# A change to a kernel

A Trainium2 kernel in Tile. Each change is traced through the code before it is run; then its result is given, and at the end why.

## The inputs

From the reference program:

~~~python
D_MODEL = 1024
BATCH = 1
SEQ = 1024
DEPTH = 1
CTX_LEN = 256
GRID_W = 64
D_MIX = D_MODEL
DN_HEAD_DIM = 128
DN_WIDTH = D_MIX // 2
DN_HEADS = DN_WIDTH // DN_HEAD_DIM
DN_CHUNK = 64
RG_WIDTH = D_MIX - DN_WIDTH
RG_BLOCKS = 8
RG_BLOCK_DIM = RG_WIDTH // RG_BLOCKS
RG_C = 8.0
CONV_K = 4
CONV_PAD_L = 2
N_GROUPS = 4
EXPERTS_PER_GROUP = 8
N_EXPERTS = N_GROUPS * EXPERTS_PER_GROUP
TOP_K = 2
D_EXPERT = D_MODEL // 4
DEEP_ALPHA = (2 * DEPTH) ** 0.25
DEEP_BETA = (8 * DEPTH) ** -0.25
LN_EPS = 1e-5
NORM_EPS = 1e-6
SPLITS = (3 * DN_WIDTH, 4 * DN_WIDTH, 4 * DN_WIDTH + 2 * DN_HEADS, 4 * DN_WIDTH + 4 * DN_HEADS,
          4 * DN_WIDTH + 4 * DN_HEADS + RG_WIDTH)
D_IN = 4 * DN_WIDTH + 4 * DN_HEADS + 2 * RG_WIDTH
kernel_name = "hybrid_deltanet_rglru_hmoe_dit"
_first_inputs = setup_inputs
_narrow_inputs = setup_inputs
~~~

## The kernel

This version passes the check below. Parts that the changes do not touch are left out, as marked.

~~~python
from contextlib import ExitStack
import numpy as np
import concourse.bass as bass
import concourse.tile as tile
from concourse import mybir
from concourse.masks import make_identity
from concourse._compat import with_exitstack
F32 = mybir.dt.float32
F32R = mybir.dt.float32r
I32 = mybir.dt.int32
AF = mybir.ActivationFunctionType
ALU = mybir.AluOpType
AX = mybir.AxisListType
PSUM = bass.MemoryType.PSUM
DRAM = bass.MemoryType.DRAM
P = 128
D = 1024
KT = D // P
NL = 1024
# ... lines 20 to 28 left out
def plan():
    blocks, runs = [], {}
    for b, pieces in enumerate(SHAPE):
# ... lines 32 to 42 left out
    for r in range(32):
        (base, s1), (base2, n2) = (runs[r] + [[runs[r][0][0] + runs[r][0][1], 0]])[:2]
        assert len(runs[r]) <= 2
        ranks.append((base, s1, base2 - s1 - base, s1 + n2))
    several = [b for b, p in enumerate(blocks) if len(p) > 1]
    assert several == list(range(several[0], len(blocks)))
    only = np.full((4, len(several), 128), 8192, dtype=np.float32)
    for j, b in enumerate(several):
        for i, (r, o, n) in enumerate(blocks[b]):
            only[i, j, o:o + n] = 0
    return blocks, ranks, several[0], np.ascontiguousarray(only.transpose(2, 0, 1).reshape(128, -1))
BLOCKS, RANKS, ONE, ONLY = plan()
NBLK = len(BLOCKS)
GROUPS = (0, 2), (2, 4), (6, 2)
PRI = 200
# ... lines 58 to 62 left out
XB, YH = 3, 12
WDVE, RY = (0, 1, 2, 3), 1
SQA, ORP, ZP, YLP = set(range(6, 8)), set(range(0, 8)), set(range(0, 8)), set(range(4, 8))
# ... lines 66 to 72 stand in the diff
         router_wg, router_bg, router_we, router_be, w_up, w_down, ranks, only, out):
    nc = tc.nc
    cst = ctx.enter_context(tc.tile_pool(name="cst", bufs=1))
    cas = ExitStack()
    ca = cas.enter_context(tc.tile_pool(name="ca", bufs=1))
    psx = [None, None, 0, 0]
    def psum_phase(nm, nj):
        if psx[0]:
            psx[0].close()
        psx[0] = ExitStack()
        psx[1] = psx[0].enter_context(tc.tile_pool(name=f"ps{nm}{nj}", bufs=1, space=PSUM, reuse_waits="tile"))
# ... lines 84 to 86 left out
    hp = hps.enter_context(tc.tile_pool(name="hp", bufs=1, side="right"))
    early = ExitStack()
    sb = early.enter_context(tc.tile_pool(name="early", bufs=1))
    def pm():
        return psx[1].tile([P, 512], F32, name="pm", tag="pm", bufs=psx[2])
# ... lines 92 to 94 left out
    def small(shape, name):
        return little[0].tile(shape, F32, name=name, tag=name, bufs=little[1])
    def rsqrt(o, v, n, add=0.0, kind=""):
# ... lines 98 to 112 left out
    half = cst.tile([P, 4], F32, name="half")
    nc.gpsimd.memset(half, -0.5)
    def rsqrt_pool(o, v, mul, add, kind=""):
# ... lines 116 to 122 left out
        nc.gpsimd.tensor_tensor(o, u, half[:, 0:n], op=ALU.pow)
# ... lines 124 to 127 left out
    def paired(t, t0, n):
        if t0 < 1024:
            v = t[:, 0:NL].rearrange("p (a r c) -> p a r c", r=4, c=64)
            return [v[:, :, 0:4:3, :] if t0 == 0 else v[:, ::-1, 2:0:-1, :]]
        v = t[:, NL:NT].rearrange("p (r c) -> p r c", c=64)
        return [v[:, 0:4:3, :], v[:, 2:0:-1, :]]
    ident = cst.tile([P, P], F32, name="ident")
    make_identity(nc, ident)
    sel32 = ca.tile([P, 32], F32, name="sel32")
    nc.vector.tensor_reduce(sel32, ident.rearrange("p (g r) -> p r g", r=32), axis=AX.X, op=ALU.add)
# ... lines 138 to 140 left out
    nc.sync.dma_start(cc[0:8, :], c[0].rearrange("(k p) -> k p", p=P))
    nc.sync.dma_start(cc[8:16, :], c_ctx.rearrange("(k p) -> k p", p=P))
    xt = {}
# ... lines 144 to 149 stand in the diff
    cT = ca.tile([P, KT, 32], F32, name="cT")
    nc.vector.memset(cT, 0.0)
    nc.vector.tensor_copy(cT[:, :, 0:2], p0[:, 0:16].rearrange("p (s k) -> p k s", s=2))
    w_ada_v = w_ada[0].rearrange("(k p) n -> p k n", p=P)
    ada = []
    def ada_rows(n):
        w = sb.tile([P, KT, 512], F32, name="wada", tag="wada", bufs=2)
        ada.append(nc.sync.dma_start(w, w_ada_v[:, :, n * 512:(n + 1) * 512]))
        if n == 0:
            for t in (8, 9):
                xt[t] = sb.tile([P, D], F32, name="xt", tag="xt", bufs=6)
                nc.sync.dma_start(xt[t], ctx_in[0, (t - 8) * P:(t - 7) * P, :])
        pr = pm()
        for k in range(KT):
            g = k % 4
            nc.tensor.matmul(pr[32 * g:32 * g + 32, :], cT[:, k, :], w[:, k, :], start=k < 4, stop=k >= 4)
        r = sb.tile([P, 512], F32, name="rows", tag="rows", bufs=2)
        nc.vector.tensor_copy(r, pr)
# ... lines 168 to 170 left out
    nc.tensor.transpose(p0[:, 16:64], br, ident[0:48, 0:48])
# ... lines 172 to 189 left out
    GT = (256, 512, 512)
    hhi = [hp.tile([P, KT, n], F32R, name=f"hhi{i}") for i, n in enumerate(GT)]
    hlo = [hp.tile([P, KT, n], F32R, name=f"hlo{i}") for i, n in enumerate(GT)]
# ... lines 193 to 197 left out
    for tiles in ((8, 9), (0, 1), (2, 3), (4, 5), (6, 7)):
        mv = sb.tile([P, 2, 2], F32, name="mv", tag="mv", bufs=3)
        for j in range(2):
            st = sb.tile([P, 2, 6], F32, name="st", tag="st", bufs=3)
# ... lines 202 to 218 left out
    for gi, (tiles, t0) in enumerate((((8, 9), 1024), ((0, 1, 2, 3), 0), ((4, 5, 6, 7), 512))):
# ... lines 220 to 223 left out
        for k in range(KT):
            pt = pm()
# ... lines 226 to 315 left out
    early.close()
    wps = ExitStack()
    wp = wps.enter_context(tc.tile_pool(name="wp", bufs=1, side="right"))
    main = ExitStack()
    sb = main.enter_context(tc.tile_pool(name="main", bufs=1))
    def g5(tag, n=NT, bufs=1):
        return sb.tile([P, n], F32, name=tag, tag=tag, bufs=bufs)
    w_in_v = w_in[0].rearrange("(k p) n -> p k n", p=P)
    unit = [0]
    def split_w(src, kk, n):
        raw = wp.tile([P, kk, n], F32, name="wraw", tag="wraw", bufs=PA["WRB"])
        s = nc.sync.dma_start(raw, src)
        if len(ada) < ADAN:
            ada.append(later(s, lastx if RAWX else ada[3]))
        hi = wp.tile([P, kk, n], F32R, name="whi", tag="whi", bufs=2)
        lo = wp.tile([P, kk, n], F32R, name="wlo", tag="wlo", bufs=2)
        i = unit[0]
        unit[0] += 1
        (nc.vector.tensor_copy if i in PA["HIV"] else nc.scalar.copy)(hi, raw)
        (nc.vector if i in PA["LOV"] else nc.gpsimd).tensor_tensor(lo, raw, hi.bitcast(F32), op=ALU.subtract)
        return hi, lo
# ... lines 337 to 349 stand in the diff
        pr = p.rearrange("p (r l) -> p r l", l=L)
        yr = yy.rearrange("p (r l) -> p r l", l=L)
        if bias is None:
            (nc.vector.tensor_scalar_mul if unit[0] in PA["C1V"] else nc.scalar.mul)(yr, pr, w(2))
        else:
            if unit[0] in PA["C1V"]:
                nc.vector.tensor_scalar(yr, pr, w(2), bias, op0=ALU.mult, op1=ALU.add)
            else:
                nc.scalar.activation(yr, pr, AF.Identity, bias=bias, scale=w(2))
        for j in (1, 0, 3):
            s = j - 2
            if s < 0:
                yo, xi = yr[:, :, -s:L], pr[:, :, 0:L + s]
            else:
                yo, xi = yr[:, :, 0:L - s], pr[:, :, s:L]
            nc.vector.scalar_tensor_tensor(yo, xi, w(j), yo, op0=ALU.mult, op1=ALU.add)
    def act_paired(dst, src, t0, n, func):
        d = paired(dst, t0, n)
        if t0 < 1024:
            nc.scalar.activation(d[0], src.rearrange("p (a b c) -> p a b c", b=2, c=64), func)
        else:
            for i in range(2):
                nc.scalar.activation(d[i], src[:, i * P:(i + 1) * P].rearrange("p (b c) -> p b c", c=64), func)
    dsc = ctx.enter_context(tc.tile_pool(name="dsc", bufs=1, space=DRAM))
# ... lines 374 to 395 left out
    done = set()
# ... lines 397 to 404 left out
        while name not in done:
            advance()
    tiles = {}
    def prep_a(h):
        kT = tiles[h, "k"]
        pss = pm()
        sq = g5("t5", bufs=2)
# ... lines 412 to 418 left out
        def tok(src, name):
            dst = g5("t5", bufs=2)
            for m0, m1 in ((0, 4), (4, 8), (8, 10)):
                pt = pm()
# ... lines 423 to 444 left out
        for d in range(2):
# ... lines 446 to 451 left out
            s_ = b if d else inu
# ... lines 453 to 475 left out
        if PA["PSS"]:
            pss = pm()
        sq = g5("t5", bufs=2)
# ... lines 479 to 505 left out
    def prep_b(h, At, bn0, inu):
# ... lines 507 to 542 left out
        ys = []
        for d in range(2):
            py = pm()
# ... lines 546 to 591 left out
    def ada_late():
        for n in range(8):
            pr = pj()
# ... lines 595 to 638 left out
        for gi, src in enumerate((rg_wa, rg_wi)):
# ... lines 640 to 689 left out
    def rg_out(j):
# ... lines 691 to 705 left out
        done.add(f"Y{j}")
        nc.sync.dma_start(yd[:, j, :], y)
    def z_gate(h):
        b_ = PA["ZB"][h]
        need(dict(q="A3", v="A3", a="B2", s="B3")[b_])
        zT = dict(q=lambda: g5("qT", NL), v=lambda: g5("vT")[:, 0:NL], a=lambda: g5("A", bufs=2)[:, 0:NL], s=lambda: g5("s4", NL, 2))[b_]()
# ... lines 712 to 715 left out
    side = ada_late()
    rest_ = [dict(x=rg, z=z_gate, g=rg_out)[c_[0]](int(c_[1])) for c_ in PA["ORD"].split()]
    nu_ = 0
    for w in [head(h) for h in range(4)] + rest_:
        for _ in w:
            nu_ += 1
            for _ in range(PA["ADV2"] if "B2" in done else PA["ADV1"]):
                advance()
            if nu_ > PA["A0"]:
                for _ in range(PA["PER"]):
# ... lines 726 to 731 stand in the diff
    cas.close()
    psx[0].close()
# ... lines 734 to 739 stand in the diff
    wo = ctx.enter_context(tc.tile_pool(name="wo", bufs=1, reuse_waits="tile"))
    fin = ExitStack()
    sb = fin.enter_context(tc.tile_pool(name="fin", bufs=1))
    def iota(name, w, pattern, base, cm, shape=None):
# ... lines 744 to 757 left out
    NONE = float(4 * NL)
    valw = rc.tile([P, 2, 2, 8], F32, name="valw")
    vi = rc.tile([P, 16], I32, name="vi")
    nc.gpsimd.iota(vi, pattern=[[0, 2], [-P, 8]], base=P * 7 - 4 * NL, channel_multiplier=1)
    nc.gpsimd.tensor_copy(valw[:, 0].rearrange("p k s -> p (k s)"), vi)
    rbias = rc.tile([P, 36], F32, name="rbias")
# ... lines 764 to 767 left out
    onl = rc.tile([P, 4, NBLK - ONE], F32, name="onl")
    nc.scalar.dma_start(onl, only.rearrange("p (i b) -> p i b", i=4))
    nc.gpsimd.tensor_scalar(onl, onl, NONE, None, op0=ALU.add)
    p1 = [ps.tile([P, 2, 2, P], F32, name=f"p1_{i}") for i in range(2)]
    p2 = ps.tile([P, 4, P], F32, name="p2")
    p3 = [ps.tile([P, 4, P], F32, name=f"p3_{d}") for d in range(2)]
    more = [ps, 0]
    def pf(use=None):
        if use == 2:
            return more[0].tile([P, 512], F32, name="pu", tag="pu", bufs=1 if more[0] is ps else 2)
        more[1] += 1
        i = more[1] % 2 if use is None else use
        return pfp.tile([P, 512], F32, name="pf", tag=f"pf{i}")
    def fetch(p, context=False):
        slot = 2 - p if context else p % 3
        w = 512 if context else 768
        t = sc.tile([P, 4, w], F32, name=f"st{slot}", tag=f"st{slot}")
        for h in range(4):
            nc.sync.dma_start(t[:, h, :], (spillc if context else spill)[h][:, p, :])
        return t
    def bcast(src, name):
# ... lines 789 to 799 stand in the diff
    def prepare():
        g1 = sb.tile([P, D], F32, name="g1", tag="h2", bufs=B_H2)
        nc.sync.dma_start(g1, md[:, 0:D].to_broadcast([P, D]))
        for i, k in enumerate((4, 5, 6, 7, 0, 1, 2, 3)):
            raw = sb.tile([P, D], F32, name="wor", tag="x1", bufs=XB)
            nc.sync.dma_start(raw, w_out[0, k * P:(k + 1) * P, :])
# ... lines 806 to 813 stand in the diff
        w["r"] = sb.tile([P, KT, 36], F32, name="wr")
        nc.sync.dma_start(w["r"][:, :, 0:4], router_wg[0].rearrange("(k p) g -> p k g", p=P))
        nc.sync.dma_start(w["r"][:, :, 4:36], router_we[0].rearrange("(k p) e -> p k e", p=P))
# ... lines 817 to 822 left out
        shb = sb.tile([P, KT, P], F32, name="shb", tag="hT", bufs=B_HT)
        nc.vector.tensor_copy(shb, mod2[:, 0, :, None].to_broadcast([P, KT, P]))
        yield 2
        pt = pf(2)
        for k in range(KT):
            nc.tensor.matmul(pt[:, 64:100], shb[:, k, :], w["r"][:, k, :], start=k == 0, stop=k == KT - 1)
        nc.vector.tensor_tensor(rbias, rbias, pt[:, 64:100], op=ALU.add)
        nc.vector.tensor_tensor(w["r"], w["r"], mod2[:, 1, :, None].to_broadcast([P, KT, 36]), op=ALU.mult)
    onw = cst.tile([P, 1], F32, name="onw")
# ... lines 832 to 843 stand in the diff
            nc.vector.scalar_tensor_tensor(x1[:, cs], x1[:, cs], a, pw, op0=ALU.mult, op1=ALU.add, **more_)
    def rest():
        for p in range(7, -1, -1):
            ts_ = slice(p * P, (p + 1) * P)
            yr = sb.tile([P, 4, P], F32, name="yr", tag="z", bufs=B_Z)
            nc.sync.dma_start(yr, yd[:, :, ts_])
            x1 = sb.tile([P, D], F32, name="x1", tag="x1", bufs=XB)
            for b in range(2):
                c0 = 64 * (p if (p + b) % 2 == 0 else 15 - p)
                nc.sync.dma_start(x1[64 * b:64 * b + 64, :], x[0, c0:c0 + 64, :])
            yh = sb.tile([P, 4, P], F32R, name="yh", tag="yh", bufs=B_Y)
            yl = sb.tile([P, 4, P], F32R, name="yl", tag="yl", bufs=B_Y)
            nc.scalar.copy(yh, yr)
            nc.gpsimd.tensor_tensor(yl, yr, yh.bitcast(F32), op=ALU.subtract)
            yield 2
            yield from project(yh, yl, 1, x1, ALPHA)
            nc.scalar.dma_start(xd[ts_, :], x1)
            yield RY
    def finish(p):
        ts_ = slice(p * P, (p + 1) * P)
        yh = sb.tile([P, 4, P], F32R, name="yh", tag="yh", bufs=B_Y)
        yl = sb.tile([P, 4, P], F32R, name="yl", tag="yl", bufs=B_Y)
        z = sb.tile([P, 4, P], F32, name="z", tag="z", bufs=B_Z)
        nc.sync.dma_start(z, zd[:, :, ts_])
        x1 = sb.tile([P, D], F32, name="x1", tag="x1", bufs=XB)
        nc.sync.dma_start(x1, xd[ts_, :])
        o = o_[p]
        sq = sb.tile([P, 4, P], F32, name="sq", tag="sq", bufs=B_SQ)
# ... lines 872 to 875 left out
        else:
            nc.scalar.activation(sq, o, AF.Square)
            nc.vector.tensor_reduce(ms, sq, axis=AX.X, op=ALU.add)
# ... lines 879 to 881 left out
        pt = pf(1)
        for h in range(4):
            nc.tensor.transpose(pt[:, h * P:(h + 1) * P], o[:, h, :], ident)
        if p in ZP:
            nc.scalar.activation(sq, pt.rearrange("p (h f) -> p h f", f=P), AF.Identity, scale=onw)
            nc.gpsimd.tensor_tensor(z, z, sq, op=ALU.mult)
        else:
            nc.vector.scalar_tensor_tensor(z, pt.rearrange("p (h f) -> p h f", f=P), onw, z, op0=ALU.mult, op1=ALU.mult)
        nc.scalar.copy(yh, z)
        (nc.gpsimd if p in YLP else nc.vector).tensor_tensor(yl, z, yh.bitcast(F32), op=ALU.subtract)
        yield 2
        sums = small([P, 3], "sums")
        yield from project(yh, yl, 0, x1, 1.0, sums)
        h2 = sb.tile([P, D], F32, name="h2", tag="h2", bufs=B_H2)
        nm = small([P, 1], "nmx")
        nc.gpsimd.tensor_scalar(nm, sums[:, 0:1], sums[:, 1:2], -1.0 / D, op0=ALU.add, op1=ALU.mult)
# ... lines 898 to 905 stand in the diff
        rs = stds(x1, nm, h2, ALPHA * ALPHA * LN_EPS, "h")
        nb = small([P, 1], "nb2")
        nc.gpsimd.tensor_tensor(nb, nm, rs, op=ALU.mult)
        nc.scalar.activation(h2, x1, AF.Identity, bias=nb, scale=rs)
        nc.scalar.dma_start(h2d[ts_, :], h2)
        normed.add(p)
        yield YH
        hT = sb.tile([P, KT, P], F32, name="hT", tag="hT", bufs=B_HT)
        for b in range(2):
            pt = pf(2)
            for k in range(4):
                nc.tensor.transpose(pt[:, k * P:(k + 1) * P], h2[:, (4 * b + k) * P:(4 * b + k + 1) * P], ident)
            nc.scalar.copy(hT[:, 4 * b:4 * b + 4, :], pt.rearrange("p (k f) -> p k f", f=P))
            yield 1
        pr = pf(2)
        for k in range(KT):
# ... lines 922 to 928 stand in the diff
        nc.scalar.activation(t, v, AF.Square, bias=nm, accum_out=var)
        rsqrt_pool(rs, var, 1.0 / D, eps, kind)
        return rs
# ... lines 932 to 939 stand in the diff
                    with tc.high_priority(a[2]):
                        a[1] = clock[0] + (next(a[0]) or 1)
                except StopIteration:
                    active.remove(a)
    S = [None] * 4
    st = {}
    for q in ((1, 0), (1, 1), (0, 0), (0, 1), (0, 2)):
        st[q] = fetch(q[1], q[0])
        if q == (1, 1):
            start(prepare())
            tick()
    def scan_step(step):
        first, last = step == 0, step == 19
        lat = step >= 4
        t = step - 4 if lat else step
# ... lines 955 to 957 left out
        s_ = st[not lat, p]
        hf = [slice(64 * ((t + d) % 2), 64 * ((t + d) % 2) + 64) for d in range(2)]
        ab = t % 2
        part = lambda h, name, c0, n=64: s_[:, h, OFF[name] + c0:OFF[name] + c0 + n]
# ... lines 962 to 989 left out
        for i, hh in enumerate(pairs):
# ... lines 991 to 996 left out
            if lat:
                for j, h in enumerate(hh):
                    nc.scalar.mul(vn[:, h, :], p1[i][:, j, 1, :], scol[:, h, 0, ab, m:m + 1])
            yield
        if not last:
            for i, hh in enumerate(pairs):
# ... lines 1003 to 1015 left out
        if lat:
            for i, hh in enumerate(pairs):
                for j, h in enumerate(hh):
                    for d in range(2):
# ... lines 1020 to 1041 stand in the diff
        return rt.tile(shape, dt, name=name, tag=name, bufs=bufs)
    O = T_([P, 2, 8, 4, 8], "O")
    Of = O.rearrange("p k m g e -> p k m (g e)")
    OO = T_([P, 8, 32], "OO")
    pos = T_([P, 8, 32], "pos")
    load = T_([P, 32], "load")
    first, places = [], []
# ... lines 1049 to 1055 stand in the diff
        V.tensor_reduce(mx, v, axis=AX.X, op=ALU.max)
        k = T_([P, nt, n], name + "k")
        V.tensor_tensor(k, v, mx[:, :, None].to_broadcast([P, nt, n]), op=ALU.is_ge)
        V.tensor_tensor(k, k, down8[:, None, 0:n].to_broadcast([P, nt, n]), op=ALU.mult)
        km = T_([P, nt], name + "km")
        V.tensor_reduce(km, k, axis=AX.X, op=ALU.max)
        V.tensor_tensor(k, k, km[:, :, None].to_broadcast([P, nt, n]), op=ALU.is_equal)
        return k, mx
    def choose(s0, n):
        ss = slice(s0, s0 + n)
        G, E4 = lgt[:, 256 + 4 * s0:256 + 4 * (s0 + n)].rearrange("p (m g) -> p m g", g=4), lgt[:, 32 * s0:32 * (s0 + n)].rearrange("p (m e) -> p m e", e=8)
        o1_, m1_ = first_max(E4, 8, 4 * n, "a")
        og, gmx = first_max(G, 4, n, "g")
        yield
        e2 = T_([P, 4 * n, 8], "e2")
        V.scalar_tensor_tensor(e2, o1_, -1e30, E4, op0=ALU.mult, op1=ALU.add)
        o2_, m2_ = first_max(e2, 8, 4 * n, "b")
        yield
        for k, o in enumerate((o1_, o2_)):
            V.tensor_tensor(O[:, k, ss], og[:, :, :, None].to_broadcast([P, n, 4, 8]), o.rearrange("p (m g) e -> p m g e", g=4), op=ALU.mult)
        V.tensor_tensor(OO[:, ss], Of[:, 0, ss], Of[:, 1, ss], op=ALU.add)
        dg = T_([P, n, 4], "dg")
        V.tensor_tensor(dg, G, gmx[:, :, None].to_broadcast([P, n, 4]), op=ALU.subtract)
        nc.scalar.activation(dg, dg, AF.Exp)
        ex = T_([P, n, 4], "ex")
        e1 = T_([P, n], "e1")
        V.tensor_tensor(ex, m2_.rearrange("p (m g) -> p m g", g=4), m1_.rearrange("p (m g) -> p m g", g=4), op=ALU.subtract)
        V.tensor_tensor(ex, ex, og, op=ALU.mult)
        V.tensor_reduce(e1, ex, axis=AX.X, op=ALU.add)
        nc.scalar.activation(e1, e1, AF.Exp)
        yield
        pg = T_([P, n], "pg")
        V.tensor_reduce(pg, dg, axis=AX.X, op=ALU.add)
        V.scalar_tensor_tensor(pg, e1, 1.0, pg, op0=ALU.add, op1=ALU.mult)
# ... lines 1090 to 1095 stand in the diff
        kcol = T_([32, 1], "kcol")
        kd_ = T_([32, 32], "kd_")
# ... lines 1098 to 1114 stand in the diff
    def split(slot, n, name, s0, T_=T_, ge=None):
        ge = T_([P, 2, n, 32], name + "ge") if ge is None else ge
        sk, ski, hii = T_([P, 2, n], name + "sk"), T_([P, 2, n], name + "ski", I32), T_([P, 2, n], name + "hii", I32)
        slo, shi = T_([P, 2, n], name + "slo"), T_([P, 2, n], name + "shi")
        V.tensor_tensor(ge, slot[:, None].to_broadcast([P, 2, n, 32]), Of[:, :, s0:s0 + n], op=ALU.mult)
        V.tensor_reduce(sk, ge, axis=AX.X, op=ALU.add)
        V.tensor_copy(ski, sk)
        V.tensor_scalar(hii, ski, 7, None, op0=ALU.arith_shift_right)
        V.tensor_copy(shi, hii)
        V.tensor_scalar(ski, ski, 127, None, op0=ALU.bitwise_and)
        V.tensor_copy(slo, ski)
        return slo, shi
    def slots(s0, n):
        slot, ge = T_([P, n, 32], "slot"), T_([P, n, 32], "sge")
        p_ = pos[:, s0:s0 + n]
        V.tensor_tensor(ge, p_, bc(kv[:, 1, :], n), op=ALU.is_ge)
        V.tensor_tensor(slot, p_, bc(kv[:, 0, :], n), op=ALU.add)
        V.tensor_tensor(ge, ge, bc(kv[:, 2, :], n), op=ALU.mult)
        V.tensor_tensor(slot, slot, ge, op=ALU.add)
        V.tensor_tensor(ge, p_, bc(kv[:, 3, :], n), op=ALU.is_ge)
# ... lines 1135 to 1141 stand in the diff
        for k in range(2):
            V.tensor_tensor(alo[:, k], io128[:, None, :].to_broadcast([P, n, P]), slo[:, k, :, None].to_broadcast([P, n, P]), op=ALU.is_equal)
        for j in range(2):
            V.tensor_tensor(bv[:, :, :, j, :], bh, valw[:, j, :, s0:s0 + n, None].to_broadcast([P, 2, n, NBLK]), op=ALU.mult)
        return alo, bv
    def table(alo, bv, n, o, start, stop):
        m = 2 * bv.shape[-1]
        for k in range(2):
            for s in range(n):
# ... lines 1151 to 1181 stand in the diff
        pc = before(s0, n)
        yield
# ... lines 1184 to 1216 stand in the diff
    for i, b in enumerate(ORDER):
# ... lines 1218 to 1250 stand in the diff
    for a in xgs:
# ... lines 1252 to 1257 stand in the diff
        if len(pieces) == 1:
            return pieces
        k = 64 if all(o % 64 == 0 and n % 64 == 0 for _, o, n in pieces) else 32
        return [(r, i, k) for r, o, n in pieces for i in range(o, o + n, k)]
    class Block:
        def __init__(self, b, pieces, cols, to, weights):
            self.xg, self.pieces, self.cols, self.to, self.weights = xgs[b % 3], pieces, cols, to, weights
            self.used = max(o + n for _, o, n in pieces)
        def gather(self):
            return nc.gpsimd.indirect_dma_start(out=self.xg, out_offset=None, in_=h2d, in_offset=bass.IndirectOffsetOnAxis(ap=self.cols, axis=0),
                                         bounds_check=NL - 1, oob_is_err=False)
        def transpose(self):
            u = self.used
            self.xT = sb.tile([P, KT, P], F32, name="xT", tag="xT", bufs=2)
            for q in range(2):
                pt = pf()
                for k in range(4):
                    nc.tensor.transpose(pt[:, k * P:k * P + u], self.xg[0:u, (4 * q + k) * P:(4 * q + k + 1) * P], ident[0:u, 0:u])
                for k in range(4):
                    i = 4 * q + k
                    if k < 2:
# ... lines 1279 to 1290 stand in the diff
        def turn(self):
            u = self.used
            pt = pf()
            for f in range(2):
                nc.tensor.transpose(pt[:, f * P:f * P + u], self.hid[0:u, f * P:(f + 1) * P], ident[0:u, 0:u])
            self.hT = sb.tile([P, 2, P], F32, name="hT", tag="hT", bufs=2)
# ... lines 1297 to 1316 stand in the diff
            b = ORDER[i]
            to = [rows_to[:, j, b - ONE:b - ONE + 1] for j in range(4)] if b >= ONE else [ri[:, b:b + 1]]
            blocks.append(Block(i, BLOCKS[b], ri[:, b:b + 1], to, wslot[:, b:b + 1]))
            blocks[i].got = blocks[i].gather()
    for i in range(3):
        make(i)
    ahead(-1, -1, after=blocks[2].got)
    blocks[0].transpose()
    for i in range(NBLK + 1):
        if i < NBLK:
            blocks[i].up(W)
            ahead(i, i - 2)
        if i > 0:
            blocks[i - 1].down(Wd)
            ahead(min(i, NBLK - 1), i - 1)
        if i + 1 < NBLK:
            blocks[i + 1].transpose()
            make(i + 3)
        if i < NBLK:
            blocks[i].turn()
    osm = sb.tile([P, D], F32, name="osm", tag="xg1")
    used = [0]
    def O_(shape, name, dt=F32):
# ... lines 1340 to 1347 left out
    V.tensor_scalar(ov, ov, 0.0, 127.0, op0=ALU.max, op1=ALU.add)
    V.tensor_copy(ovi, ov)
    V.tensor_scalar(ovi, ovi, 7, None, op0=ALU.arith_shift_right)
# ... lines 1351 to 1354 left out
    V.tensor_tensor(ov, oin, ov, op=ALU.subtract)
# ... lines 1356 to 1360 left out
    V.tensor_tensor(oslot, pos, bc(ov, 8), op=ALU.add)
    V.scalar_tensor_tensor(oslot, oge, BIG, oslot, op0=ALU.mult, op1=ALU.add)
# ... lines 1363 to 1366 left out
    with tc.For_i(0, nov, 1):
        jn = O_([P, 1], "jn")
        V.tensor_scalar_add(jn, jb, float(NBLK))
        bv = O_([P, 2, 8, 2], "obv")
# ... lines 1371 to 1373 left out
        pt = psm.tile([P, 512], F32, name="ptab", tag="ptab")
        for k in range(2):
            alo = sb.tile([P, 8, P], F32, name="xT", tag="xT", bufs=2)
            V.tensor_tensor(alo, io128[:, None, :].to_broadcast([P, 8, P]), oslo[:, k, :, None].to_broadcast([P, 8, P]), op=ALU.is_equal)
            for s in range(8):
                nc.tensor.matmul(pt[:, 0:2], alo[:, s, :], bv[:, k, s, :], start=k == s == 0, stop=k == 1 and s == 7)
        ori, ow = rows_of(pt, 1, "ob")
# ... lines 1381 to 1383 left out
        V.tensor_reduce(ef, le, axis=AX.X, op=ALU.add)
        ei = O_([1, 1], "ei", I32)
        V.tensor_copy(ei, ef)
        V.tensor_scalar_add(jb, jb, 1.0)
        e = nc.sync.value_load(ei[0:1, 0:1], min_val=0, max_val=31)
# ... lines 1389 to 1409 stand in the diff
        ts, two = (t0, t0 + 1), slice(t0, t0 + 2)
# ... lines 1411 to 1417 stand in the diff
                nc.vector.tensor_scalar_mul(var, var, 1.0 / D)
                nc.vector.tensor_scalar_mul(mean, nm, -1.0)
            else:
# ... lines 1421 to 1424 left out
        for t in ts:
            nc.vector.scalar_tensor_tensor(xs[t], xs[t], mv[:, t, 0:1], lg1, op0=ALU.subtract, op1=ALU.mult)
# ... lines 1427 to 1430 left out
        for t in ts:
            x_ = xs[t]
# ... lines 1433 to 1447 left out
_OUTS = [((1, 1024, 1024), 'float32')]
def kernel(**inputs):
# ... lines 1450 to 1456 left out
    for name, a in {**{n: inputs[n] for n in _INS}, **packed, **_CONSTS}.items():
        a = np.ascontiguousarray(a)
        arrays[f"in_{name}_dram"] = a
        args.append(nc.dram_tensor(f"in_{name}_dram", a.shape, _mybir.dt.from_np(a.dtype), kind="ExternalInput").ap())
    for i, (shape, dtype) in enumerate(_OUTS):
        dt = _mybir.dt.from_np(np.dtype(dtype))
        args.append(nc.dram_tensor(f"out_{i}_dram", shape, dt, kind="ExternalOutput").ap())
# ... lines 1464 to 1466 left out
    got = tuple(r.results[0][f"out_{i}_dram"] for i in range(len(_OUTS)))
    return got[0]
~~~

## The check

Each version is built for the chip and then run in the instruction-level simulator with its race detector on. The run must end, and the outputs must be finite and agree with the reference within bounds. A version can fail by a data race, a semaphore race, a deadlock, NaN or inf, wrong values, a read of memory that it has not written, or a refusal by the build. The simulator fills memory that was never written with NaN and refuses most reads of bytes that still belong to an earlier tile. Tile gives a tile its slot at its first write; tiles of one tag take their slots in the order in which the code first writes them, while other ready work may be reordered; a deadlock over slots is found when the kernel is built. The race detector takes semaphore waits and drains, with what follows from them, as order. Queue order serves between TensorE's matmuls and transposes, except in the row-tile case below; on another engine it does not order a compute instruction's write after an earlier compute instruction's read, whatever the distance. It also counts as data races, when nothing orders them, two engines on one PSUM bank and 32-partition quadrant, reads included; two matmuls from different row tiles of one tiling mode into one bank and quadrant; and two Pool instructions in which different Q7 cores both read or both write the same 16 partitions, the cores being counted from each operand's start partition. A wait on an engine's compute instruction covers its earlier compute instructions. Most reads of SBUF or PSUM bytes last written under another tensor's name are refused, padding included.

## Change 1, to the kernel above

~~~diff
--- before.py
+++ after.py
@@ -66,7 +66,7 @@
 YB = 3
 DEPTH = 2
 PA = {'ORD': 'x0 z1 x1 g0 z2 z0 x2 x3 g1 g2 g3 z3', 'ZB': 'qvsa', 'ADV1': 1, 'ADV2': 2, 'PER': 1, 'A0': 0, 'SQB': 1, 'GELU': 0, 'GSTG': 1, 'PM': (4, 4), 'HIV': (3, 8, 10, 14, 17, 20, 23), 'LOV': (2, 4, 21), 'C1V': (0, 1, 3, 4, 5, 14, 15, 19, 23), 'PSS': 0, 'TOK': (('kt', 4), ('v', 4)), 'EMV': 0, 'RGV': 0, 'CVB': 3, 'WRB': 3, 'HO': 'kvq', 'SQP': 0, 'YMA': 0}
-RING = 6, 6
+UNITS = 18
 @with_exitstack
 def hybrid_block(ctx, tc, x, c, ctx_in, c_ctx, w_ada, b_ada, w_in, conv_qkv_w, dn_a_log, dn_dt_bias, dn_onorm_w,
          rg_conv_w, rg_conv_b, rg_wa, rg_ba, rg_wi, rg_bi, rg_lambda, w_out, ln_g, ln_b,
@@ -144,6 +144,9 @@
     def later(s, after):
         tc.add_manual_dep(s.ins, after.ins.name, mybir.DependencyInfo(mybir.DependencyClass.Sync, mybir.DependencyReason.SCHED_ONLY), reason="needed sooner")
         return s
+    def fill(n, after, bank):
+        for _ in range(n):
+            later(nc.tensor.matmul(bank[:, 0:P], ident, ident, start=True, stop=True), after)
     nc.scalar.activation(cc, cc, AF.Silu)
     p0 = pm()
     nc.tensor.transpose(p0[:, 0:16], cc, ident[0:16, 0:16])
@@ -337,13 +340,14 @@
     def mm3(o, lh, ll, rh, rl, start, stop):
         nc.tensor.matmul(o, lh, rh, start=start, stop=False)
         nc.tensor.matmul(o, lh, rl, start=False, stop=False)
-        nc.tensor.matmul(o, ll, rh, start=False, stop=stop)
+        return nc.tensor.matmul(o, ll, rh, start=False, stop=stop)
+    end = []
     def proj_cm(col, ctx_too):
         hi, lo = split_w(w_in_v[:, :, col:col + P], KT, P)
         for gi, t0, n in ((0, 1024, 256), (1, 0, 512), (2, 512, 512))[0 if ctx_too else 1:]:
             p = pj()
             for k in range(KT):
-                mm3(p[:, :n], hi[:, k, :], lo[:, k, :], hhi[gi][:, k, :], hlo[gi][:, k, :], k == 0, k == KT - 1)
+                end[:] = [mm3(p[:, :n], hi[:, k, :], lo[:, k, :], hhi[gi][:, k, :], hlo[gi][:, k, :], k == 0, k == KT - 1)]
             yield p[:, :n], t0, n
     def conv(yy, p, t0, w, bias):
         L = 64 if t0 < 1024 else 256
@@ -726,6 +730,7 @@
                     next(side, None)
     for _ in side:
         pass
+    fill(24, end[0], pm())
     main.close()
     wps.close()
     hps.close()
@@ -734,6 +739,7 @@
     ALPHA = 2.0 ** 0.25
     pfp = ctx.enter_context(tc.tile_pool(name="pf", bufs=1, space=PSUM, reuse_waits="tile"))
     rc = ctx.enter_context(tc.tile_pool(name="rc", bufs=1))
+    rt = ctx.enter_context(tc.tile_pool(name="rt", bufs=1, side="right", reuse_waits="tile"))
     scs, pss = ExitStack(), ExitStack()
     sc = scs.enter_context(tc.tile_pool(name="scan", bufs=1, side="right"))
     ps = pss.enter_context(tc.tile_pool(name="pscan", bufs=1, space=PSUM, reuse_waits="tile"))
@@ -789,11 +795,11 @@
         t = sb.tile([P, D], F32, name=name)
         nc.sync.dma_start(t, src.to_broadcast([P, D]))
         return t
-    whi = [wo.tile([P, KT, 512], F32R, name=f"whi{n}", tag=f"w{2 + n}") for n in range(2)]
-    wlo = [[wo.tile([P, 4, 512], F32R, name=f"wlo{n}{q}", tag=f"d{2 + 2 * n + q}") for q in range(2)] for n in range(2)]
+    whi = [[wo.tile([P, 4, 512], F32R, name=f"whi{n}{q}", tag=f"u{n if q else 10 + n}") for q in range(2)] for n in range(2)]
+    wlo = [[wo.tile([P, 4, 512], F32R, name=f"wlo{n}{q}", tag=f"u{2 + n if q else (12, 17)[n]}") for q in range(2)] for n in range(2)]
     lgt = rc.tile([P, 288], F32, name="lgt")
     h2d = dsc.tile([NL, D], F32, name="h2d", tag="h2d")
-    acc = [dsc.tile([NL, 512], F32, name=f"acc{q}", tag=f"acc{q}") for q in range(2)]
+    acc = dsc.tile([NL, D], F32, name="acc", tag="acc")
     xd = dsc.tile([NL, D], F32, name="xd", tag="xd")
     mod2 = rc.tile([P, 2, KT], F32, name="mod2")
     w = {}
@@ -806,8 +812,8 @@
             (nc.vector if i in WDVE else nc.gpsimd).tensor_tensor(raw, raw, g1, op=ALU.mult)
             for n in range(2):
                 cs = slice(n * 512, (n + 1) * 512)
-                nc.scalar.copy(whi[n][:, k, :], raw[:, cs])
-                nc.gpsimd.tensor_tensor(wlo[n][k // 4][:, k % 4, :], raw[:, cs], whi[n][:, k, :].bitcast(F32), op=ALU.subtract)
+                nc.scalar.copy(whi[n][k // 4][:, k % 4, :], raw[:, cs])
+                nc.gpsimd.tensor_tensor(wlo[n][k // 4][:, k % 4, :], raw[:, cs], whi[n][k // 4][:, k % 4, :].bitcast(F32), op=ALU.subtract)
             if i == 3:
                 start(rest())
             yield 3 if i < 4 else 8
@@ -832,12 +838,13 @@
     nc.sync.dma_start(onw, dn_onorm_w[0].rearrange("(p o) -> p o", o=1))
     o_ = {}
     normed, through = set(), set()
+    seen = []
     def project(yh, yl, half, x1, a, sums=None):
         for n in range(2):
             cs = slice(n * 512, (n + 1) * 512)
             pw = pf(n if half else 0)
             for k in range(4):
-                mm3(pw, yh[:, k, :], yl[:, k, :], whi[n][:, 4 * half + k, :], wlo[n][half][:, k, :], k == 0, k == 3)
+                end[:] = [mm3(pw, yh[:, k, :], yl[:, k, :], whi[n][half][:, k, :], wlo[n][half][:, k, :], k == 0, k == 3)]
                 if k % 2:
                     yield 1
             more_ = dict(accum_out=sums[:, n:n + 1]) if sums is not None else {}
@@ -898,8 +905,7 @@
         rs = stds(x1, nm, h2, LN_EPS, "x")
         nc.vector.scalar_tensor_tensor(x1, x1, nm, w["lg"], op0=ALU.add, op1=ALU.mult)
         nc.vector.scalar_tensor_tensor(x1, x1, rs, w["lb"], op0=ALU.mult, op1=ALU.add, accum_out=sums[:, 2:3])
-        for q in range(2):
-            nc.scalar.dma_start(acc[q][ts_, :], x1[:, q * 512:(q + 1) * 512])
+        nc.scalar.dma_start(acc[ts_, :], x1)
         yield 2
         nm = small([P, 1], "nmh")
         nc.gpsimd.tensor_scalar(nm, sums[:, 2:3], -1.0 / D, None, op0=ALU.mult)
@@ -922,7 +928,7 @@
             nc.tensor.matmul(pr[:, 0:36], hT[:, k, :], w["r"][:, k, :], start=k == 0, stop=k == KT - 1)
         s_ = 7 - p
         nc.vector.tensor_tensor(lgt[:, 32 * s_:32 * s_ + 32], pr[:, 4:36], rbias[:, 4:36], op=ALU.add)
-        nc.vector.tensor_tensor(lgt[:, 256 + 4 * s_:260 + 4 * s_], pr[:, 0:4], rbias[:, 0:4], op=ALU.add)
+        seen[:] = [nc.vector.tensor_tensor(lgt[:, 256 + 4 * s_:260 + 4 * s_], pr[:, 0:4], rbias[:, 0:4], op=ALU.add)]
         through.add(p)
     def stds(v, nm, t, eps, kind):
         var, rs = small([P, 1], "var" + kind), small([P, 1], "rs2" + kind)
@@ -932,8 +938,13 @@
     active, clock = [], [0]
     def start(g, before=0):
         active.append([g, clock[0], before])
+    routes = []
     def tick():
         clock[0] += 1
+        for r in list(routes):
+            if r[0] in through and (r[1] is ps or more[0] is not ps):
+                routes.remove(r)
+                start(r[2]())
         for a in list(active):
             if a[1] <= clock[0]:
                 try:
@@ -1020,22 +1031,6 @@
                         nc.tensor.matmul(p2[hf[d], h, :], part(h, "p", 64 * d)[hf[d]], vn[hf[d], h, :], start=True, stop=True)
                 nc.vector.tensor_tensor(o_[p][:, 2 * i:2 * i + 2, :], p2[:, 2 * i:2 * i + 2, :], o_[p][:, 2 * i:2 * i + 2, :], op=ALU.add)
                 yield
-    for step in range(20):
-        t = step - 4
-        for _ in scan_step(step):
-            tick()
-        if 1 <= t <= 5:
-            st[0, t + 2] = fetch(t + 2)
-        elif 8 <= t <= 12:
-            st[0, 12 - t] = fetch(12 - t)
-        if t >= 8:
-            start(finish(15 - t), PRI if t >= 14 else 0)
-    scs.close()
-    pss.close()
-    psm = ctx.enter_context(tc.tile_pool(name="psm", bufs=1, space=PSUM, reuse_waits="tile"))
-    rt = ctx.enter_context(tc.tile_pool(name="rt", bufs=1, side="right", reuse_waits="tile"))
-    me = ctx.enter_context(tc.tile_pool(name="me", bufs=1, side="right", reuse_waits="tile"))
-    more[0] = psm
     V = nc.vector
     BIG = float(1 << 20)
     def T_(shape, name, dt=F32, bufs=1):
@@ -1049,7 +1044,6 @@
     nE = T_([P, 32], "nE")
     kv = T_([P, 4, 32], "kv")
     permi = T_([1, 32], "permi", I32)
-    ptab = psm.tile([P, 512], F32, name="ptab", tag="ptab")
     bc = lambda a, n: a[:, None, :].to_broadcast([P, n, 32])
     def first_max(v, n, nt, name):
         mx = T_([P, nt], name + "mx")
@@ -1090,6 +1084,8 @@
         V.reciprocal(pg, pg)
         V.tensor_copy(valw[:, 1, 0, ss], pg)
         V.tensor_tensor(valw[:, 1, 1, ss], pg, e1, op=ALU.mult)
+    def bank():
+        return pf(2) if more[0] is ps else psm.tile([P, 512], F32, name="py", tag="py", bufs=3)
     def rank(load):
         key = T_([P, 32], "key")
         V.scalar_tensor_tensor(key, load, 32.0, iodn, op0=ALU.mult, op1=ALU.add)
@@ -1098,17 +1094,15 @@
         V.tensor_tensor(kd_, key[0:32, :], ident[0:32, 0:32], op=ALU.mult)
         V.tensor_reduce(kcol, kd_, axis=AX.X, op=ALU.add)
         V.tensor_scalar(kd_, key[0:32, :], kcol, None, op0=ALU.is_lt)
-        pk = psm.tile([P, 512], F32, name="py", tag="py", bufs=3)
+        pk = bank()
         nc.tensor.matmul(pk[:, 0:32], on128[0:32, :], kd_, start=True, stop=True)
-        yield
         rt_ = T_([32, 32], "rt_")
         V.tensor_scalar(rt_, pk[0:32, 0:32], iocol[0:32, :], None, op0=ALU.is_equal)
         re = T_([32, 32], "re")
         V.transpose(re, rt_)
         nc.tensor.matmul(pk[0:1, 256:288], iocol[0:32, :], re, start=True, stop=True)
         V.tensor_copy(permi, pk[0:1, 256:288])
-        yield
-        krt = T_([32, 4, 32], "krt")
+        krt = T_([P, 4, 32], "bk")[0:32]
         V.tensor_tensor(krt, rt_[:, None, :].to_broadcast([32, 4, 32]), kr[:, :, None].to_broadcast([32, 4, 32]), op=ALU.mult)
         nc.tensor.matmul(pk[:, 64:192], on128[0:32, :], krt, start=True, stop=True)
         V.tensor_copy(kv, pk[:, 64:192].rearrange("p (i e) -> p i e", e=32))
@@ -1135,7 +1129,7 @@
         V.scalar_tensor_tensor(slot, ge, BIG, slot, op0=ALU.mult, op1=ALU.add)
         slo, shi = split(slot, n, "m", s0)
         if not places:
-            places.append(wo.tile([P, 2, 8, P], F32, name="places", tag="d5"))
+            places.append(wo.tile([P, 2, 8, P], F32, name="places", tag="u17"))
         alo = places[0][:, :, s0:s0 + n, :]
         bh, bv = T_([P, 2, n, NBLK], "bh"), T_([P, 2, n, 2, NBLK], "bv")
         V.tensor_tensor(bh, io128[:, None, None, 0:NBLK].to_broadcast([P, 2, n, NBLK]), shi[:, :, :, None].to_broadcast([P, 2, n, NBLK]), op=ALU.is_equal)
@@ -1151,31 +1145,34 @@
                 nc.tensor.matmul(o[:, 0:m], alo[:, k, s, :], bv[:, k, s], start=start and k == s == 0, stop=stop and k == 1 and s == n - 1)
     def rows_of(pt, n, name):
         ri, w = T_([P, n], name + "ri", I32), T_([P, n], name + "w")
-        V.tensor_scalar(ri, pt[:, 0:n], NONE, None, op0=ALU.add)
+        got = V.tensor_scalar(ri, pt[:, 0:n], NONE, None, op0=ALU.add)
         V.tensor_copy(w, pt[:, n:2 * n])
+        if n == NBLK:
+            fill(26, got, psm.tile([P, 512], F32, name="py", tag="py", bufs=3))
         return ri, w
     def before(s0, n):
         Z = T_([P, n + 1, 32], "Z")
         V.memset(Z[:, 0, :], 0.0)
         for m in range(n):
             V.tensor_tensor(Z[:, m + 1, :], Z[:, m, :], OO[:, s0 + m], op=ALU.add)
-        pc = psm.tile([P, 512], F32, name="py", tag="py", bufs=3)
+        pc = bank()
         nc.tensor.matmul(pc[:, 0:32 * n + 32], on128, Z, start=True, stop=False)
         nc.tensor.matmul(pc[:, 0:32 * n], lts, OO[:, s0:s0 + n], start=False, stop=True)
         return pc
     def counted(s0, n, pc):
         V.tensor_tensor(pos[:, s0:s0 + n, :], pc[:, 0:32 * n].rearrange("p (m e) -> p m e", e=32), bc(load, n), op=ALU.add)
-        V.tensor_tensor(nE if s0 + n == 8 else load, pc[:, 32 * n:32 * n + 32], load, op=ALU.add)
+        return V.tensor_tensor(nE if s0 + n == 8 else load, pc[:, 32 * n:32 * n + 32], load, op=ALU.add)
     def route_first():
         s0, n = GROUPS[0]
-        yield from choose(s0, n)
-        pc = before(s0, n)
-        yield
+        for _ in choose(s0, n):
+            yield
         with tc.high_priority(300):
+            pc = before(s0, n)
             V.tensor_copy(load, pc[:, 32 * n:32 * n + 32])
-            yield from rank(load)
-        V.tensor_copy(pos[:, 0:n, :], pc[:, 0:32 * n].rearrange("p (m e) -> p m e", e=32))
-        ahead(-1, -1, 2)
+            V.tensor_copy(pos[:, 0:n, :], pc[:, 0:32 * n].rearrange("p (m e) -> p m e", e=32))
+            rank(load)
+        known.append(True)
+        ahead(-1, -1)
     def route_mid():
         s0, n = GROUPS[1]
         yield from choose(s0, n)
@@ -1184,33 +1181,40 @@
         counted(s0, n, pc)
         while 0 not in normed:
             yield
+        fill(10, end[0], psm.tile([P, 512], F32, name="py", tag="py", bufs=3))
         for s0, n in GROUPS[0:2]:
             table(*slots(s0, n), n, ptab, s0 == 0, False)
             yield
     def route_last():
         s0, n = GROUPS[2]
+        fill(18, seen[0], psm.tile([P, 512], F32, name="py", tag="py", bufs=3))
         for _ in choose(s0, n):
             pass
-        counted(s0, n, before(s0, n))
+        got = counted(s0, n, before(s0, n))
+        fill(14, got, psm.tile([P, 512], F32, name="py", tag="py", bufs=3))
         table(*slots(s0, n), n, ptab, False, True)
-    sb_moe = []
-    def place(tag, shape, i, last):
-        pool = me if i < 2 else wo if i <= last else sb_moe[0]
-        return pool.tile(shape, F32, name=f"{tag}{i}", tag=f"{tag}{i}")
+    sb_moe = {}
+    known = []
+    def pool_of(i):
+        return (wo if i < 4 else sb_moe.get("me") if i < 10 else (wo if "me" in sb_moe else None) if i < 13
+                else sb_moe.get("moe") if i < 17 else sb_moe.get("routed"))
+    def place(i, shape):
+        return pool_of(i).tile(shape, F32, name=f"u{i}", tag=f"u{i}")
     loads = []
     def behind(s, after):
         for o in ([after] if after is not None else []) + loads[-DEPTH:][:1] * (len(loads) >= DEPTH):
             tc.add_manual_dep(s.ins, o.ins.name, mybir.DependencyInfo(mybir.DependencyClass.Sync, mybir.DependencyReason.SCHED_ONLY), reason="needed sooner")
         loads.append(s)
-    def load_w(e, i, after=None):
-        w = place("w", [P, KT, 512], i, 3)
-        sl = bass.ds(e, 1)
-        src = w_up[sl].rearrange("o p (k f) -> p (o k) f", k=KT)
-        for q in range(2):
-            behind(nc.sync.dma_start(w[:, 4 * q:4 * q + 4, :], src[:, 4 * q:4 * q + 4, :]), None if q else after)
-        return w
-    def load_d(e, i, after=None):
-        w = place("d", [P, 2, D], i, 5)
+    def load_w(e, places, after=None):
+        ws = []
+        src = w_up[bass.ds(e, 1)].rearrange("o p (k f) -> p (o k) f", k=KT)
+        for q, i in enumerate(places):
+            w = place(i, [P, 4, 512])
+            behind(nc.sync.dma_start(w, src[:, 4 * q:4 * q + 4, :]), None if q else after)
+            ws.append(w)
+        return ws
+    def load_d(e, places, after=None):
+        w = place(places[0], [P, 2, D])
         behind(nc.sync.dma_start(w, w_down[bass.ds(e, 1)].rearrange("o p (k f) -> p (o k) f", k=2)), after)
         return w
     uses = {}
@@ -1218,33 +1222,52 @@
         for r, _, _ in BLOCKS[b]:
             uses.setdefault(r, []).append(i)
     regs, W, Wd = {}, {}, {}
-    free = [list(range(n)) for n in RING]
+    free = list(range(UNITS))
     held = [{}, {}]
-    def ahead(done, done_d, most=32, after=None):
-        for h, f, k in zip(held, free, (done, done_d)):
+    def ahead(done, done_d, after=None):
+        for h, k in zip(held, (done, done_d)):
             for r in sorted(h, key=lambda r: uses[r][-1]):
                 if uses[r][-1] <= k:
-                    f.append(h.pop(r))
-        for r in list(uses)[:most]:
-            for ws, h, f, load, last in ((W, held[0], free[0], load_w, 3), (Wd, held[1], free[1], load_d, 5)):
-                if r not in ws and f and (sb_moe or f[0] <= last):
+                    free.extend(h.pop(r))
+        if not known:
+            return
+        for r in uses:
+            for ws, h, load, n in ((W, held[0], load_w, 2), (Wd, held[1], load_d, 1)):
+                if r not in ws:
+                    if len(free) < n or any(pool_of(i) is None for i in free[:n]):
+                        return
                     if r not in regs:
                         regs[r] = nc.sync.value_load(permi[0:1, r:r + 1], min_val=0, max_val=31)
-                    h[r] = f.pop(0)
+                    h[r] = free[:n]
+                    del free[:n]
                     ws[r] = load(regs[r], h[r], after)
-    parts_ = [route_first, route_mid]
-    while active:
-        for (s0, n), go in zip(GROUPS, list(parts_)):
-            if go and 8 - s0 - n in through:
-                parts_[GROUPS.index((s0, n))] = None
-                start(go())
+    routes[:] = [(8 - sum(GROUPS[0]), ps, route_first), (8 - sum(GROUPS[1]), None, route_mid)]
+    for step in range(20):
+        t = step - 4
+        for _ in scan_step(step):
+            tick()
+        if 1 <= t <= 5:
+            st[0, t + 2] = fetch(t + 2)
+        elif 8 <= t <= 12:
+            st[0, 12 - t] = fetch(12 - t)
+        if t >= 8:
+            start(finish(15 - t), PRI if t >= 14 else 0)
+    scs.close()
+    pss.close()
+    psm = ctx.enter_context(tc.tile_pool(name="psm", bufs=1, space=PSUM, reuse_waits="tile"))
+    me = ctx.enter_context(tc.tile_pool(name="me", bufs=1, side="right", reuse_waits="tile"))
+    more[0] = psm
+    ptab = psm.tile([P, 512], F32, name="ptab", tag="ptab")
+    sb_moe["me"] = me
+    ahead(-1, -1)
+    while active or routes:
         tick()
     fin.close()
     more[0] = None
     little[:] = cst, 2
     sb = ctx.enter_context(tc.tile_pool(name="moe", bufs=1, reuse_waits="tile"))
-    sb_moe.append(sb)
-    ahead(-1, -1, 4)
+    sb_moe["moe"] = sb
+    ahead(-1, -1)
     gt2 = sb.tile([P, D], F32, name="gt2", tag="gt2")
     nc.scalar.dma_start(gt2, md[:, 3072:4096].to_broadcast([P, D]))
     xgs = [sb.tile([P, D], F32, name=f"xg{i}", tag=f"xg{i}") for i in range(3)]
@@ -1252,6 +1275,7 @@
         nc.gpsimd.memset(a, 0.0)
     route_last()
     ri, wslot = rows_of(ptab, NBLK, "tb")
+    sb_moe["routed"] = wo
     rows_to = T_([P, 4, NBLK - ONE], "rows_to", I32)
     V.tensor_tensor(rows_to, ptab[:, None, ONE:NBLK].to_broadcast([P, 4, NBLK - ONE]), onl, op=ALU.add)
     def parts(pieces):
@@ -1279,12 +1303,20 @@
                         nc.scalar.activation(self.xT[:, i, 0:u], pt[:, k * P:k * P + u], AF.Identity, bias=mod2[:, 0, i:i + 1], scale=mod2[:, 1, i:i + 1])
                     else:
                         nc.vector.tensor_scalar(self.xT[:, i, 0:u], pt[:, k * P:k * P + u], mod2[:, 1, i:i + 1], mod2[:, 0, i:i + 1], op0=ALU.mult, op1=ALU.add)
+        def in_turn(self):
+            last = []
+            def turn(m):
+                if last and len(self.pieces) > 1:
+                    later(m, last[0])
+                last[:] = [m]
+            return turn
         def up(self, ws):
             u = self.used
             pu = psm.tile([P, 512], F32, name="pu", tag="pu", bufs=2)
+            turn = self.in_turn()
             for k in range(KT):
                 for r, o, n in parts(self.pieces):
-                    nc.tensor.matmul(pu[o:o + n, :], self.xT[:, k, o:o + n], ws[r][:, k, :], start=k == 0, stop=k == KT - 1)
+                    turn(nc.tensor.matmul(pu[o:o + n, :], self.xT[:, k, o:o + n], ws[r][k // 4][:, k % 4, :], start=k == 0, stop=k == KT - 1))
             self.hid = sb.tile([P, 256], F32, name="hid", tag="hid", bufs=2)
             nc.scalar.activation(self.hid[0:u], pu[0:u, 0:256], AF.Silu)
             nc.vector.tensor_tensor(self.hid[0:u], self.hid[0:u], pu[0:u, 256:512], op=ALU.mult)
@@ -1297,20 +1329,18 @@
             nc.scalar.copy(self.hT[:, :, 0:u], pt[:, 0:256].rearrange("p (f t) -> p f t", t=P)[:, :, 0:u])
         def down(self, ws):
             u = self.used
-            ys = []
+            turn = self.in_turn()
+            y = sb.tile([P, D], F32, name="y", tag="y", bufs=YB)
             for q in range(2):
-                y = sb.tile([P, 512], F32, name="y", tag="y", bufs=2 * YB)
-                ys.append(y)
                 qs = slice(q * 512, (q + 1) * 512)
                 py = psm.tile([P, 512], F32, name="py", tag="py", bufs=3)
                 for f in range(2):
                     for r, o, n in parts(self.pieces):
-                        nc.tensor.matmul(py[o:o + n, :], self.hT[:, f, o:o + n], ws[r][:, f, qs], start=f == 0, stop=f == 1)
-                nc.vector.scalar_tensor_tensor(y[0:u], py[0:u, :], self.weights[0:u], gt2[0:u, qs], op0=ALU.mult, op1=ALU.mult)
+                        turn(nc.tensor.matmul(py[o:o + n, :], self.hT[:, f, o:o + n], ws[r][:, f, qs], start=f == 0, stop=f == 1))
+                nc.vector.scalar_tensor_tensor(y[0:u, qs], py[0:u, :], self.weights[0:u], gt2[0:u, qs], op0=ALU.mult, op1=ALU.mult)
             for (r, o, n), to in zip(self.pieces, self.to):
-                for q, y in enumerate(ys):
-                    nc.gpsimd.indirect_dma_start(out=acc[q], out_offset=bass.IndirectOffsetOnAxis(ap=to[0:o + n], axis=0), in_=y[0:o + n], in_offset=None,
-                                                 bounds_check=NL - 1, oob_is_err=False, compute_op=ALU.add)
+                nc.gpsimd.indirect_dma_start(out=acc, out_offset=bass.IndirectOffsetOnAxis(ap=to[0:o + n], axis=0), in_=y[0:o + n], in_offset=None,
+                                             bounds_check=NL - 1, oob_is_err=False, compute_op=ALU.add)
     blocks = []
     def make(i):
         if i < NBLK:
@@ -1389,21 +1419,20 @@
         one = Block(0, [(0, 0, P)], ori, [ori], ow)
         one.gather()
         one.transpose()
-        one.up([load_w(e, 0)])
+        one.up([load_w(e, (0, 1))])
         one.turn()
-        one.down([load_d(e, 0)])
-    gb = place("w", [P, 2, D], 2, 3)
+        one.down([load_d(e, (2,))])
+    gb = place(3, [P, 2, D])
     lg1, lb1 = gb[:, 0, :], gb[:, 1, :]
     nc.sync.dma_start(lg1, ln_g[0, 1:2, :].to_broadcast([P, D]))
     nc.sync.dma_start(lb1, ln_b[0, 1:2, :].to_broadcast([P, D]))
     xs = []
     for i in range(4):
-        x2 = place("d", [P, 2, D], 1 + i, 5)
+        x2 = place(4 + i, [P, 2, D])
         for q in range(2):
             t = 2 * i + q
             xs.append(x2[:, q, :])
-            for h in range(2):
-                nc.sync.dma_start(xs[t][:, h * 512:(h + 1) * 512], acc[h][t * P:(t + 1) * P, :])
+            nc.sync.dma_start(xs[t], acc[t * P:(t + 1) * P, :])
     mv = cst.tile([P, 8, 2], F32, name="mv3")
     rs = cst.tile([P, 8], F32, name="rs3")
     for t0 in range(0, 8, 2):
@@ -1411,7 +1440,7 @@
         for t in ts:
             x_, mean, var = xs[t], mv[:, t, 0:1], mv[:, t, 1:2]
             if t in (3, 5, 6, 7):
-                sq = sb.tile([P, D], F32, name="sq2", tag="xT", bufs=2)
+                sq = sb.tile([P, D], F32, name="sq2", tag="y", bufs=YB)
                 nm = small([P, 1], "nm3")
                 nc.scalar.activation(sq, x_, AF.Identity, scale=-1.0 / D, accum_out=nm)
                 nc.scalar.activation(sq, x_, AF.Square, bias=nm, accum_out=var)
~~~

### Trace

1. Hunks in order.
- `RING` becomes `UNITS = 18`.
- `fill` adds dummy matmuls of `ident` into a bank. `mm3` returns its last matmul, kept in `end`. There is a fill of 24 into a `pm()` bank before `main.close()`.
- `rt` opens before `scan`, on the right side.
- `whi`/`wlo` become eight 8 KiB halves under tags `u0`–`u3`, `u10`–`u12`, `u17`. `acc` becomes one `[NL, D]` DRAM tile.
- `seen` keeps a DVE instruction; `routes` starts the routing from `tick`, possibly inside the scan.
- The scan loop moves below the routing definitions. `bank()` chooses `pu` in `ps`, or `py` in `psm`. `rank` loses its yields, and `krt` takes tag `bk`. `places` takes `u17`.
- Further fills go into `py` banks.
- The weight rings become one free list of 18 units.
- `in_turn` adds matmul-to-matmul dependencies. `y` is `[P, D]`, with one scatter per piece.
- The tail uses units 3–7, and `sq2` takes tag `y`.

2. Unit sizes. `[P, 4, 512]` and `[P, 2, D]` in fp32 are 8192 bytes per partition, and so is `places` `[P, 2, 8, P]`. `wo` holds 8 units = 64 KiB; before it held w2, w3 (2 × 16) and d2–d5 (4 × 8) = 64 KiB. `me` holds u4–u9 = 48 KiB; before, w0, w1, d0, d1 = 48. `moe` holds u13–u16 = 32 KiB; before, w4, w5 = 32. `y` is 3 × 4 KiB against 6 × 2 KiB. No growth. New is `rt` alongside `scan`; the `scan` tiles are largely left out (three `st` slots of 12 KiB are visible), so that total cannot be formed. `rt` is below `scan` on the right stack, and `me` opens after `scan` closes, so the nesting is proper.

3. PSUM. During the scan: two `p1`, one `p2`, two `p3`, one `pu`, two `pf` = 8 banks. Afterwards: `pu` 2, `py` 3, `ptab` 1, `pf` 2 = 8. `ptab` is now made after `psm` opens; its users are `route_mid`, `route_last` and later code. `route_mid` has `None` in its route, so `more[0] is not ps` must hold first. Space closes.

4. Can `bank()` on the single `pu` slot deadlock? In `route_first`, `pc = before(s0, n)` takes `pu`, then `load` and `pos[:, 0:n, :]` are copied out, and only then does `rank(load)` take `pk`. The `pos` copy was formerly after `rank`; it now precedes it. No yield lies between, so `finish` cannot place its own `pf(2)` among them in code. In `finish`, each `pt = pf(2)` is copied by `nc.scalar.copy` before its yield, and `pr` is read by DVE at once. Each tile's last read precedes the next first write. Closed. If `choose` ends only after the scan, `more[0]` is `psm` and `py` has three slots.

5. `krt = T_([P, 4, 32], "bk")[0:32]`: `first_max(..., "b")` makes `name + "k"` = `bk`, which is `o2_`. Its last use is the `O[:, k, ss]` product, before `rank`. Size: 512 bytes against 16 × 8 × 4 = 512 for n = 4. All 32 partitions that the matmul reads are written by the preceding `tensor_tensor`. Closed.

6. Route start. `8 - sum((0, 2))` = 6, so `route_first` begins once 6 is in `through`; p = 7 and 6 occupy slots 0 and 1 of `lgt`. `route_mid` waits for p = 2. `load`, `O`, `OO`, `pos` are created before the scan loop runs, and so are `known`, `ahead` and `routes`. `scan_step` has its own `first, last`, so the outer list `first` does no harm. The early `tick()` after `start(prepare())` sees `routes` empty.

7. First `ahead(-1, -1)`, inside the scan: r0 takes W units 0, 1 and Wd unit 2, all in `wo`. The next W wants 3, 4; `pool_of(4)` is `sb_moe.get("me")` = None, so it returns. u0–u2 held `whi[n][1]` and `wlo[0][1]`, read by `rest`. `rest` costs about 2 + 4 + 1 = 7 ticks for each of 8 positions, while `finish(7)` starts only at step 12. The new writes wait for those readers in any case.

8. Second `ahead`, after `sb_moe["me"] = me`, with `known` set: W [3, 4], Wd [5]; W [6, 7], Wd [8]; W [9, 10], Wd [11]; then [12, 13] stops, as `moe` is absent. u10 and u11 are `whi[0][0]` and `whi[1][0]`, which `finish(0)` still reads, and its code comes after this call. Does the load overwrite live weights, or lock up? A tile takes its slot at its first write, so the load waits for every reader of the old tile. Those readers need `z`, `x1` and `o_`, none of which depends on a loaded expert. The `z` and `xd` loads are issued on `nc.sync` later in code, yet they are ready work under other tags and may be put before the blocked load. The `behind` chain binds only expert loads. No cycle appears; this is still the riskiest spot.

9. u17: `places` is first written in `slots`, called by `route_mid` after `while 0 not in normed`, so the last `wlo[1][0]` reads are already in code. Expert loads get unit 17 only after `sb_moe["routed"] = wo`, which follows `route_last` and its `table`. Closed.

10. Enough units for every block? Before `up(i)` the last call was `ahead(i - 1, i - 2)`. At worst, with four pieces, block i − 1 keeps 4 Wd units and block i needs up to 4 × 2 + 3 = 11: 15 of 18. Before `down(i)`, `ahead` has run with `done = i`, which frees W units. Each freed unit has its readers in code already, so reuse waits backwards only.

11. Indexing. Projection: `whi[n][k // 4][:, k % 4, :]` is written, `whi[n][half][:, k, :]` is read. Expert: `ws[r][k // 4][:, k % 4, :]` against loads of `src[:, 4 * q:4 * q + 4, :]`. In the overflow loop, `[load_w(e, (0, 1))]` indexed by r = 0 gives the list of two halves, and `[load_d(e, (2,))]` a tile. `pool_of(0..3)` is `wo`, and 4–7 are `me` for `x2`. All match.

12. `fill`. Operands are `ident` in SBUF twice, output 128 fp32 columns in PSUM: legal for TensorE. Each fill has its own tile, which nothing reads, with `start=True`; the Trainium skill's PSUM page says that such a flag clears bits only in that bank, so no other group is touched. `end[0]` is set by projections before the first use, `seen[0]` by `finish`. A slot comes free only after its earlier readers, so no two engines share the bank. `rows_of` fills only for `n == NBLK`, not with n = 1 inside the loop.

13. `in_turn` adds a dependency only for several pieces and only on the preceding matmul, so it points backwards. In the loop there is one piece and no such edge.

14. `acc`: `finish` writes whole rows, scatters add `y[0:o + n]`, and both halves `y[0:u, qs]` are written with u at least o + n. The Trainium skill's DMA page warns that an accumulate beside another access of the same bytes loses writes; all go through one tracked tile, so Tile orders them. `oob_is_err=False` still drops masked rows. The final load takes all 1024 columns. `sq2` is 4 KiB, as `y` is.

15. Weighing. No certain fault was found. The riskiest new access is the early load into u10 and u11 while `finish` still has reads to come; the slot rule at first write and the independence of `finish` from expert loads close it. Unformed `scan` plus `rt` space is the remaining doubt. The forecast is that the change passes.

Verdict before the run: it passes the check (chance of passing: 77 in 100).

### Result

The version passed the check. It also gave the right result on a Trainium2 chip.

## Why change 1 passed

A near version deadlocked:

~~~text
DeadlockException: Deadlock detected!
Tile mslo_7676 (needed by I-7684, InstTensorCopy from kernel.py::1119) is waiting for a slot of tag 'mslo' (without tag= or offset=, a tile's tag is its name) of pool 'rt' (bufs=1); all of that tag's slots are held by mslo_7643.
Tile bv_7686 (needed by I-7690, InstTensorTensor from kernel.py::1139) is waiting for a slot of tag 'bv' (without tag= or offset=, a tile's tag is its name) of pool 'rt' (bufs=1); all of that tag's slots are held by bv_7654.
Tile places_7652 (needed by I-7656, InstTensorTensor from kernel.py::1137) is waiting for a slot of tag 'u13' of pool 'wo' (bufs=1); all of that tag's slots are held by u13_7405.
[cut]
~~~

From that version to this one (the hunks that bear on the fault; 3 others are left out):

~~~diff
--- before.py
+++ after.py
@@ -797,5 +797,5 @@
         return t
     whi = [[wo.tile([P, 4, 512], F32R, name=f"whi{n}{q}", tag=f"u{n if q else 10 + n}") for q in range(2)] for n in range(2)]
-    wlo = [[wo.tile([P, 4, 512], F32R, name=f"wlo{n}{q}", tag=f"u{2 + n if q else 12 + n}") for q in range(2)] for n in range(2)]
+    wlo = [[wo.tile([P, 4, 512], F32R, name=f"wlo{n}{q}", tag=f"u{2 + n if q else (12, 17)[n]}") for q in range(2)] for n in range(2)]
     lgt = rc.tile([P, 288], F32, name="lgt")
     h2d = dsc.tile([NL, D], F32, name="h2d", tag="h2d")
@@ -1130,5 +1130,5 @@
         slo, shi = split(slot, n, "m", s0)
         if not places:
-            places.append(wo.tile([P, 2, 8, P], F32, name="places", tag="u13"))
+            places.append(wo.tile([P, 2, 8, P], F32, name="places", tag="u17"))
         alo = places[0][:, :, s0:s0 + n, :]
         bh, bv = T_([P, 2, n, NBLK], "bh"), T_([P, 2, n, 2, NBLK], "bv")
@@ -1197,5 +1197,6 @@
     known = []
     def pool_of(i):
-        return wo if i < 4 or 10 <= i < 14 and "me" in sb_moe else sb_moe.get("me") if i < 10 else sb_moe.get("moe") if i >= 14 else None
+        return (wo if i < 4 else sb_moe.get("me") if i < 10 else (wo if "me" in sb_moe else None) if i < 13
+                else sb_moe.get("moe") if i < 17 else sb_moe.get("routed"))
     def place(i, shape):
         return pool_of(i).tile(shape, F32, name=f"u{i}", tag=f"u{i}")
@@ -1275,4 +1276,5 @@
     route_last()
     ri, wslot = rows_of(ptab, NBLK, "tb")
+    sb_moe["routed"] = wo
     rows_to = T_([P, 4, NBLK - ONE], "rows_to", I32)
     V.tensor_tensor(rows_to, ptab[:, None, ONE:NBLK].to_broadcast([P, 4, NBLK - ONE]), onl, op=ALU.add)
~~~

The likeliest break was a unit shared between the routing table's operand and early expert weights. `places` feeds `table`, whose `ptab` gives `rows_of`, the gathers and so every expert matmul that would free a weight unit. An expert tile holding the unit before `places` is first written therefore waits on itself. The rule is Tile's: a slot goes by first write, and a later tile waits for the holder's readers.

The near version put `places` on `u13`, and its `pool_of` gave unit 13 as `wo` once `"me" in sb_moe`. With units 0 to 11 taken in threes, `ahead` takes [12, 13] for the next up-projection. The message agrees: `places_7652` waits for tag `u13` of pool `wo`, held by `u13_7405`, a name that `place` gives. The message does not name the holder's readers; in the printed code they are the block matmuls of `up`, which alone reads the tiles in `W`. The `mslo` and `bv` lines likely follow, as the second group's tiles wait on the first's stalled readers.

Here 13 returns `sb_moe.get("moe")`, None at that call, so `ahead` stops. `places` has `u17`, and `sb_moe.get("routed")` opens 17 only after `route_last()` and `rows_of`. The near build stopped before any run, so it says nothing about `in_turn`.

The trace in hindsight. Step 9 decided it: unit 17 reaches experts only after `sb_moe["routed"] = wo`. Step 8 stopped at [12, 13], where the near version's `ahead` went on, because 13 now belongs to `moe`, which is not yet open. Step 15 ranked the u10/u11 loads as riskiest; the near run shows the `places` unit was the place that broke.

Step 8 rested on a guess that the `z` and `xd` loads "may be put before the blocked load". Step 10's "15 of 18" rested on left-out `SHAPE` and `ORDER`, and did not count experts with a later second run. The result settles both for this build, and the unformed `scan` plus `rt` space of step 2.

To carry over. When prefetched weights and a routing scratch tile share slot tags, check that no weight whose readers depend on the routing result can be first written in that slot before the scratch tile.
